# A change to a kernel

A Trainium2 kernel in Tile. Each change is traced through the code before it is run; then its result is given, and at the end why.

## The reference

~~~python
import numpy as np
def setup_inputs():
    rows = 8192
    cols = 8192
    return {
        "x": np.random.randn(rows, cols).astype(np.float32),
    }
def reference(
    x: np.ndarray,
) -> np.ndarray:
    return np.linalg.norm(x, ord=np.inf, axis=1)
import numpy as _np_drawn
_drawn = setup_inputs
def setup_inputs():
    _np_drawn.random.seed(21931611)
    return _drawn()
~~~

## The kernel

This version passes the check below.

~~~python
import copy
import logging
logging.getLogger("concourse").setLevel(logging.ERROR)
from contextlib import ExitStack
import concourse.bass as bass
import concourse.tile as tile
from concourse import mybir
from concourse._compat import with_exitstack
F32 = mybir.dt.float32
X = mybir.AxisListType.X
LOADS = [
    [(0, 8192), (1, 6784)], [(2, 8192), (3, 4992)], [(4, 8192), (5, 3712)],
    [(6, 8192)], [(8, 8192)], [(10, 8192)],
    [(7, 7040)], [(9, 6912)], [(11, 5888)], [(13, 5376)], [(15, 4736)],
    [(5, 4480)], [(12, 3712)], [(15, 3456)], [(3, 3200)], [(13, 2816)],
    [(14, 2176)], [(11, 2304)], [(12, 2048)], [(14, 1664)], [(14, 1664)],
    [(1, 1408)], [(9, 1280)], [(7, 1152)], [(12, 1024)], [(14, 1024)],
    [(14, 896)], [(12, 768)], [(14, 768)], [(12, 640)],
]
PAIRS = [1, 3, 5, 7, 9, 11, 13, 15]
JOIN = 24
def start_first_load_early(nc):
    sp = mybir.EngineType.SP
    first, *rest = nc.main_func.blocks
    for block in rest:
        insts = block.instructions
        for i, ins in enumerate(insts):
            if ins.engine == sp and type(ins).__name__ == "InstDMACopy":
                assert not ins.sync_info.on_wait
                moved = insts[i]
                block.instructions = insts[:i] + insts[i + 1 :]
                head = first.instructions
                at = next(k for k, h in enumerate(head) if h.engine == sp)
                first.instructions = head[:at] + [moved] + head[at:]
                return
def open_without_vector(nc):
    dve, pool = mybir.EngineType.DVE, mybir.EngineType.Pool
    main = nc.main_func.blocks[0]
    out = []
    for i in main.instructions:
        kind = type(i).__name__
        if i.engine == dve and kind in ("InstDrain", "InstEventSemaphore"):
            continue
        if i.engine == pool and kind == "InstEventSemaphore":
            waits = [
                copy.replace(s, wait_value=s.wait_value - 1)
                for s in i.sync_info.on_wait
            ]
            updates = [
                copy.replace(s, update_value=s.update_value - 1)
                for s in i.sync_info.on_update
            ]
            assert all(s.update_value == 3 for s in updates)
            i = copy.replace(
                i, sync_info=mybir.SyncInfo(on_wait=waits, on_update=updates)
            )
        out.append(i)
    main.instructions = out
def finish_on_pool(stores, sems):
    def hook(nc):
        pool = mybir.EngineType.Pool
        after, end = nc.main_func.blocks[-2:]
        after.instructions = [
            i for i in after.instructions if type(i).__name__ == "InstUnconditionalBranch"
        ]
        insts = end.instructions
        assert type(insts[0]).__name__ == "InstDrain"
        assert not (insts[0].sync_info and insts[0].sync_info.on_wait)
        at = next(k for k, i in enumerate(insts) if type(i).__name__ == "InstISA")
        drain, clear = insts[at - 1], insts[at]
        assert drain.engine == clear.engine == pool
        assert type(drain).__name__ == "InstDrain"
        assert clear.ant_dict["mode"] == 1
        lo, hi = clear.ant_dict["range_first"], clear.ant_dict["range_last"]
        def clear_range(first, last):
            instr = list(clear.instr)
            assert instr[13:15] == [lo, hi]
            instr[13:15] = [first, last]
            return mybir.InstISA(
                isa_opcode=clear.isa_opcode,
                instr=instr,
                op_name=clear.op_name,
                ant_dict=clear.ant_dict | {"range_first": first, "range_last": last},
                ant_isa_is_sequencer_only=clear.ant_isa_is_sequencer_only,
                verify=clear.verify,
                name=nc.get_next_instruction_name(),
                engine=clear.engine,
                ins=[],
                outs=[],
            )
        ids = sorted(set(range(lo, hi + 1)) | {s.num for s in sems})
        ids = [i for i in ids if i != stores.num]
        tail, a = [], ids[0]
        for i, j in zip(ids, ids[1:] + [None]):
            if j != i + 1:
                tail.append(clear_range(a, i))
                a = j
        back = dict(sync_type="semaphore", id=stores.num, ant_name=stores.name)
        tail.append(
            mybir.InstEventSemaphore(
                name=nc.get_next_instruction_name(),
                engine=pool,
                ins=[],
                outs=[],
                sync_info=mybir.SyncInfo(
                    on_wait=[
                        mybir.SyncWait(wait_mode="sem-ge-imm", wait_value=32, **back)
                    ],
                    on_update=[
                        mybir.SyncUpdate(
                            update_mode="sem-sub-imm", update_value=32, **back
                        )
                    ],
                ),
            )
        )
        end.instructions = insts[1 : at - 1] + tail
    return hook
@with_exitstack
def kernel_body(
    ctx: ExitStack,
    tc: tile.TileContext,
    x: bass.AP,
    out: bass.AP,
    G: int = 4,
    B: int = 2,
    SLOTS: int = 3,
    PAD: int = 128,
):
    nc = tc.nc
    P = nc.NUM_PARTITIONS
    rows, cols = x.shape
    W = B * cols
    R = SLOTS * W + PAD * 4
    n_tail = sum(n for load in LOADS for _, n in load) // cols
    n_bulk_rows = rows // P - n_tail
    assert n_bulk_rows % (G * B) == 0
    A = n_bulk_rows // (G * B)
    K = A * G
    assert K % SLOTS == 0
    split = n_bulk_rows * P
    x_b = x[:split].rearrange("(a p n b) c -> a n p (b c)", p=P, a=A, n=G, b=B)
    out_b = out[:split].rearrange("(a p n b) -> p a (n b)", p=P, a=A, n=G, b=B)
    x_t = x[split:].rearrange("(p t) c -> p (t c)", p=P)
    out_t = out[split:].rearrange("(p t) -> p t", p=P)
    ctx.enter_context(tc.tile_critical(no_gpsimd_drain=True))
    sbuf = lambda name, n: ctx.enter_context(nc.sbuf_tensor(name, [P, n], F32))
    sem = lambda name: ctx.enter_context(nc.semaphore(name=name))
    r_bulk = sbuf("r_bulk", A * G * B)
    r_tail = sbuf("r_tail", n_tail)
    parts = sbuf("parts", 2 * len(PAIRS))
    sbuf("gap", PAD - (32 + A * G * B + n_tail + 2 * len(PAIRS)) % PAD)
    ring = sbuf("ring", R)
    full = [sem(f"slot{s}") for s in range(SLOTS)]
    landed = [sem(f"landed{j}") for j in range(len(LOADS))]
    done = sem("done")
    stores = sem("stores")
    def absmax(o, i):
        return nc.vector.reduce_max(
            out=o, in_=i, axis=X, apply_absolute_value=True
        ).then_inc(done, 1)
    pieces, met, at_col = [], {}, {}
    for j, load in enumerate(LOADS):
        for r, n in load:
            pieces.append((j, r, n))
            at_col[j, r] = met.get(r, 0)
            met[r] = met.get(r, 0) + n
    assert all(met[r] == cols for r in range(n_tail))
    of_row = [[k for k, s in enumerate(pieces) if s[1] == r] for r in range(n_tail)]
    here, start, slot = K % SLOTS * W, [], []
    for j, load in enumerate(LOADS):
        w = sum(n for _, n in load)
        ks = of_row[load[0][0]]
        joined = load[0][0] in PAIRS
        ends = pieces[ks[-1]][0] == j and not joined
        n_part = len(ks) - 1 if ends else 0
        at = -(-(here + n_part) // PAD) * PAD
        if at + w > R:
            at = -(-n_part // PAD) * PAD
        start.append(at)
        slot.append(at - n_part)
        here = at + w
    used = [(s * W, (s + 1) * W, K - SLOTS + s + 1) for s in range(SLOTS)]
    plan, free, count, wrote = [], [], K, {}
    for j, load in enumerate(LOADS):
        at, w = start[j], sum(n for _, n in load)
        free.append(max([c for a, b, c in used if a < at + w and at < b], default=0))
        lo = at
        for i, (r, n) in enumerate(load):
            ks = of_row[r]
            k = next(k for k in ks if pieces[k][0] == j)
            own, frm, count = 0, lo, count + 1
            if r in PAIRS:
                o = parts[:, 2 * PAIRS.index(r) + ks.index(k) :][:, :1]
            elif k == ks[-1]:
                o, frm = r_tail[:, r : r + 1], slot[j] if len(ks) > 1 else lo
                own = max([wrote[q] for q in ks[:-1]], default=0)
            else:
                to = slot[pieces[ks[-1]][0]] + ks.index(k)
                o = ring[:, to : to + 1]
                free[j] = max([free[j]] + [c for a, b, c in used if a <= to < b])
                used.append((to, to + 1, count))
                wrote[k] = count
            used.append((frm, lo + n, count))
            plan.append((j if i == 0 else None, own, o, ring[:, frm : lo + n]))
            lo += n
        if j == JOIN:
            ks = [k for r in PAIRS for k in of_row[r]]
            assert all(pieces[k][0] < j for k in ks)
            last = K + 1 + max(ks)
            count += 1
            plan.append(
                (
                    None,
                    last,
                    r_tail[:, PAIRS[0] :: PAIRS[1] - PAIRS[0]],
                    parts[:].rearrange("p (r k) -> p r k", k=2),
                )
            )
    for k, c in wrote.items():
        j = pieces[of_row[pieces[k][1]][-1]][0]
        for m in range(pieces[k][0] + 1, j + 1):
            w = sum(n for _, n in LOADS[m])
            assert start[m] + w <= slot[j] or start[m] >= start[j]
    for k in range(K):
        if k >= SLOTS:
            nc.sync.wait_ge(done, k - SLOTS + 1)
        s = k % SLOTS
        nc.sync.dma_start(
            out=ring[:, s * W : (s + 1) * W], in_=x_b[k // G, k % G]
        ).then_inc(full[s], 16)
    for j, load in enumerate(LOADS):
        w = sum(n for _, n in load)
        src = load[0][0] * cols + at_col[j, load[0][0]]
        nc.sync.wait_ge(done, free[j])
        nc.sync.dma_start(
            out=ring[:, start[j] : start[j] + w], in_=x_t[:, src : src + w]
        ).then_inc(landed[j], 16)
    nc.sync.wait_ge(done, count)
    nc.sync.dma_start(out=out_t, in_=r_tail[:]).then_inc(stores, 16)
    with nc.vector.Fori(0, K // SLOTS) as i:
        for s in range(SLOTS):
            nc.vector.wait_ge(full[s], 16)
            nc.vector.sem_inc(full[s], -16)
            absmax(
                r_bulk[:, bass.ds(i * (SLOTS * B) + s * B, B)],
                ring[:, s * W : (s + 1) * W].rearrange("p (b c) -> p b c", b=B),
            )
    for j, own, o, i in plan:
        if own:
            nc.vector.wait_ge(done, own)
        if j is not None:
            nc.vector.wait_ge(landed[j], 16)
        absmax(o, i)
    nc.scalar.wait_ge(done, count - 2)
    nc.scalar.dma_start(
        out=out_b, in_=r_bulk[:].rearrange("p (a n) -> p a n", a=A)
    ).then_inc(stores, 16)
    nc.at_finalize(start_first_load_early)
    nc.at_finalize(finish_on_pool(stores, full + landed + [done]))
    nc.at_finalize(open_without_vector)
_INS = ['x']
_OUTS = [((8192,), 'float32')]
def kernel(**inputs):
    import numpy as _np
    import concourse.bacc as _bacc
    import concourse.tile as _tile
    from concourse import mybir as _mybir
    from concourse.bass_utils import run_bass_kernel_spmd as _run
    nc = _bacc.Bacc("TRN2", target_bir_lowering=False, num_devices=1)
    arrays, args = {}, []
    for name in _INS:
        a = _np.ascontiguousarray(inputs[name])
        if a.dtype.kind in "iu":
            a = a.astype(_np.int64)
        arrays[f"in_{name}_dram"] = a
        args.append(nc.dram_tensor(f"in_{name}_dram", a.shape, _mybir.dt.from_np(a.dtype), kind="ExternalInput").ap())
    for i, (shape, dtype) in enumerate(_OUTS):
        dt = _mybir.dt.from_np(_np.dtype(dtype))
        args.append(nc.dram_tensor(f"out_{i}_dram", shape, dt, kind="ExternalOutput").ap())
    with _tile.TileContext(nc) as tc:
        kernel_body(tc, *args)
    r = _run(nc, [arrays], core_ids=[0])
    got = tuple(r.results[0][f"out_{i}_dram"] for i in range(len(_OUTS)))
    return got[0]
~~~

## The check

Each version is built for the chip and then run in the instruction-level simulator with its race detector on. The run must end, and the outputs must be finite and agree with the reference within bounds. A version can fail by a data race, a semaphore race, a deadlock, NaN or inf, wrong values, a read of memory that it has not written, or a refusal by the build. The simulator fills memory that was never written with NaN and refuses most reads of bytes that still belong to an earlier tile. Tile gives a tile its slot at its first write; tiles of one tag take their slots in the order in which the code first writes them, while other ready work may be reordered; a deadlock over slots is found when the kernel is built. The race detector takes semaphore waits and drains, with what follows from them, as order. Queue order serves between TensorE's matmuls and transposes, except in the row-tile case below; on another engine it does not order a compute instruction's write after an earlier compute instruction's read, whatever the distance. It also counts as data races, when nothing orders them, two engines on one PSUM bank and 32-partition quadrant, reads included; two matmuls from different row tiles of one tiling mode into one bank and quadrant; and two Pool instructions in which different Q7 cores both read or both write the same 16 partitions, the cores being counted from each operand's start partition. A wait on an engine's compute instruction covers its earlier compute instructions. Most reads of SBUF or PSUM bytes last written under another tensor's name are refused, padding included.

## Change 1, to the kernel above

~~~diff
--- before.py
+++ after.py
@@ -257,8 +257,6 @@
         out=out_b, in_=r_bulk[:].rearrange("p (a n) -> p a n", a=A)
     ).then_inc(stores, 16)
     nc.at_finalize(start_first_load_early)
-    nc.at_finalize(finish_on_pool(stores, full + landed + [done]))
-    nc.at_finalize(open_without_vector)
 _INS = ['x']
 _OUTS = [((8192,), 'float32')]
 def kernel(**inputs):
~~~

### Trace

1. The diff has one hunk. It drops two registrations: `nc.at_finalize(finish_on_pool(stores, full + landed + [done]))` and `nc.at_finalize(open_without_vector)`. `start_first_load_early` stays. No tensor, shape, index or ring slot changes. The opening block's barrier, the closing blocks, and the closing treatment of `stores`, `full`, `landed` and `done` are touched.

2. `open_without_vector`: it deletes DVE's `InstDrain` and `InstEventSemaphore` from the first block, and lowers Pool's wait and update values by 1, asserting that each update becomes 3. Without it the values are one higher (updates of 4) and DVE takes part again. Does any count now disagree? Both the lowered values and the removed DVE signals go together, so the builder's own opening comes back whole. This closes on the pairing inside that one function.

3. Does the remaining early load depend on that opening? `start_first_load_early` moves the first SP DMA, bulk k=0, which writes `ring[:, 0:16384]` and increments `full[0]` by 16. It asserts `not ins.sync_info.on_wait`. The DMA's first reader waits with `nc.vector.wait_ge(full[s], 16)`. DVE starting later after the restored barrier only delays that wait. No opening instruction is printed that touches `ring` or `full[0]`.

4. Bulk values: the LOADS column counts come to 16 rows, so n_bulk_rows = 64-16 = 48, A = 48/8 = 6, K = 24, SLOTS = 3. The load at k=0 has no wait; k=3 waits `done` >= 1; k=12 waits `done` >= 10; k=23 waits `done` >= 21. On DVE each trip waits `full[s]` >= 16 and subtracts 16, eight trips per slot. A refill of a slot is issued only after the reduce that follows the subtraction has incremented `done`, so full[s] never mixes two loads. None of this is altered.

5. Tail values: each load j has its own `landed[j]`, and its issue waits for `free[j]`. The plan's reduces wait for `landed[j]`, and where a partial is read back, for `own`. The joined reduce waits for `last`. These lines stay as they were, so output values are unaffected.

6. Stores: SP waits `done` >= count, then sends `out_t` with +16 on `stores`. ACT waits `done` >= count-2, then sends `out_b` with +16. By then all 24 bulk reduces are done, since count is beyond 24 by the whole tail. The data sent is complete.

7. Who waits for `stores`? The only wait in the text is inside the removed hook: `mybir.SyncWait(wait_mode="sem-ge-imm", wait_value=32, **back)`, followed by a subtract of 32. After the change no printed line waits for `stores`. The two DMAs end asynchronously: the Trainium skill's DMA page states that only the full 16 means all data landed, and the fixed cost of about 2 us is mostly completion. An engine drain on SP or ACT is not stated to cover its DMAs.

8. What does the closing do instead? The hook shows the builder's own end: an `InstISA` on Pool with `range_first`/`range_last`, a clear of semaphores lo..hi, preceded by a Pool drain. The hook rebuilt that clear with `ids = [i for i in ids if i != stores.num]`, so that `stores` was kept out of any clear. It also emptied the block before it, apart from branches. With the hook gone, the original clear runs over its unsplit range.

9. Does that clear, or one in the emptied block, reach `stores`? The exclusion has effect only if `stores.num` lies in lo..hi, because the list passed in is `full + landed + [done]` without it. The union with the sems, on the other hand, suggests that some numbers may lie outside. The numbers and the emptied block's contents are not printed, so this cannot be settled.

10. If it does reach it, nothing orders the DMAs' +16 increments before the clear: Pool has no wait on `stores`, SP and ACT have passed their issue, and a barrier between engines says only that the DMAs were issued. That is an unordered increment and clear. If it does not reach it, the stores still finish in the simulator, nothing reads the DRAM outputs, and the run ends cleanly, with semaphores left non-zero.

11. Weighing: no data race, deadlock, NaN or value fault was found; the opening is restored consistently. The one opening for failure is the unwaited `stores` against the closing clear, which the removed code handled with special care. The forecast is a semaphore race, with a pass as the serious alternative because the cleared range is unseen.

Verdict before the run: it fails with a semaphore race (chance of passing: 36 in 100).

### Result

The version failed with a semaphore race.

~~~text
SemaphoreRace: The program ends on core 0 but no engine of the core is ordered after these semaphore increments. Wait for each on core 0 before the program ends (a plain Pool drain also waits for Pool's own DMAs):
  semaphore $134 stores: Activation (I-248) (incremented it to 16), SP (I-163) (incremented it to 32)
~~~

## Trying a fix

Step 7 found it: no line waits for `stores`. I-248 on Activation is the `out_b` store, bringing it to 16; I-163 on SP is the `out_t` store, bringing it to 32. A wait for 32 must return, outside the dropped hooks; SP already ends on a store.

~~~diff
--- before.py
+++ after.py
@@ -257,4 +257,5 @@
         out=out_b, in_=r_bulk[:].rearrange("p (a n) -> p a n", a=A)
     ).then_inc(stores, 16)
+    nc.sync.wait_ge(stores, 32)
     nc.at_finalize(start_first_load_early)
 _INS = ['x']
~~~

Only the two stores raise `stores`, by 16 each, so SP passes at 32 with both increments counted. ACT's store waits only for `done`, so no cycle of waits arises. The moved load is still SP's first DMA. What remains open is the unprinted closing: it likely orders Pool's clear after SP, and `done` and `landed` may keep values that a later check dislikes. A pass is expected. Chance of passing: 85 in 100.

The patched version passed the check.

The pass confirms that one wait for both stores on SP cures the fault; the patched version was not run on a chip. Nothing printed follows that wait on SP, and both hooks stay dropped. "A wait for 32 must return" is too strong: separate semaphores, each waited for at 16, would also cover both increments. The forecast's closing order and later check on `done` and `landed` were guesses at left-out lines.

## Why change 1 failed

The rule comes from the check's message: some engine of the core has to be ordered after each DMA's semaphore increment before the program ends. Before the change, Pool's wait in `finish_on_pool` supplied that order for both output stores. For the chip, the DMA page of the Trainium skill says that only the full 16 shows that a DMA's data has landed, so the failing program may end with output still in flight.

The trace in hindsight. Step 7 decided it. The mechanism preferred in steps 10 and 11 differs from the one reported. Step 10 is false in "the run ends cleanly": DMA increments that no engine of the core is ordered after are refused at program end. Step 11 is false in "against the closing clear": the message names only the end of the program. Steps 9 and 10 rested on the unseen range `lo..hi` and the unseen emptied block; the runs leave that range unknown, but the verdict did not need it. The recount of step 6 agrees: K = 24 and 33 pieces plus the joined reduce give count = 58, so ACT waits for 56. The patched version passes with the builder's own opening and closing in place, which bears out step 2.

To carry over. When a change drops waits, in a finalize hook or elsewhere, list every semaphore increment that only those waits covered. Check that, for each one made by a DMA, some engine of the core is still ordered after it before the program ends; a wait for its full increment gives that order and, for Pool's own DMAs, a plain Pool drain does too.
